# A change to a kernel

A Trainium2 kernel in raw Bass. Each change is traced through the code before it is run; then its result is given, and at the end why.

## The inputs

From the reference program:

~~~python
D_MODEL = 1024
BATCH = 1
SEQ = 256
DEPTH = 2
CTX_LEN = 256
GRID_W = 64
N_HEADS = 8
QK_NOPE = 64
QK_ROPE = 32
QK_DIM = QK_NOPE + QK_ROPE
V_DIM = 64
Q_LORA = 384
KV_LORA = 256
ROPE_BASE = 10000.0
Q_BLOCK = 128
ATTN_W = N_HEADS * V_DIM
ATTN_SCALE = QK_DIM ** -0.5
POOL_WINDOWS = (2, 4, 8, 16)
POOL_GROUPS = 4
POOL_GC = 128
POOL_W = POOL_GROUPS * POOL_GC
FFT_GROUPS = 4
FFT_GC = 128
FFT_W = FFT_GROUPS * FFT_GC
N_BRANCH = 3
OFF_Q = 0
OFF_KV = OFF_Q + Q_LORA
OFF_KR = OFF_KV + KV_LORA
OFF_POOL = OFF_KR + QK_ROPE
OFF_FFT = OFF_POOL + POOL_W
OFF_GATE = OFF_FFT + FFT_W
IN_COLS = OFF_GATE + N_BRANCH * D_MODEL
D_FF = 2816
N_EXPERTS = 8
TOP_K = 2
D_FF_EXPERT = 2816
N_DENSE = (DEPTH + 1) // 2
N_MOE = DEPTH // 2
EPS = 1e-6
kernel_name = "hybrid_mla_pool_fourier_moe_dit"
_drawn_inputs = setup_inputs
def setup_inputs(seed: int = 0) -> dict:
    key = jax.random.key(seed)
    ks = iter(jax.random.split(key, 40))
    D = D_MODEL
    def nrm(shape, scale):
        return jax.random.normal(next(ks), shape, jnp.float32) * scale
    def gain(shape):
        return 1.0 + nrm(shape, 0.02)
    return {
        'x': nrm((BATCH, SEQ, D), 1.0),
        'c': nrm((BATCH, D), 1.0),
        'ctx': nrm((BATCH, CTX_LEN, D), 1.0),
        'c_ctx': nrm((D,), 1.0),
        'w_mod': nrm((DEPTH, D, 6 * D), 0.5 * D ** -0.5),
        'b_mod': nrm((DEPTH, 6 * D), 0.02),
        'g_norm1': gain((DEPTH, D)),
        'w_in': nrm((DEPTH, D, IN_COLS), D ** -0.5),
        'b_gate': nrm((DEPTH, N_BRANCH * D), 0.02),
        'g_q': gain((DEPTH, Q_LORA)),
        'w_uq': nrm((DEPTH, Q_LORA, N_HEADS, QK_DIM), Q_LORA ** -0.5),
        'g_kv': gain((DEPTH, KV_LORA)),
        'w_ukv': nrm((DEPTH, KV_LORA, N_HEADS, QK_NOPE + V_DIM), KV_LORA ** -0.5),
        'w_pool': nrm((DEPTH, POOL_GROUPS, POOL_GC, POOL_GC), POOL_GC ** -0.5),
        's_pool': 1.0 + nrm((DEPTH, POOL_W), 0.1),
        'w_oa': nrm((DEPTH, ATTN_W, D), ATTN_W ** -0.5),
        'w_ob': nrm((DEPTH, POOL_W, D), POOL_W ** -0.5),
        'w_oc': nrm((DEPTH, FFT_W, D), FFT_W ** -0.5),
        'w_out': nrm((DEPTH, D, D), D ** -0.5),
        'g_norm2': gain((DEPTH, D)),
        'ffn_w1': nrm((N_DENSE, D, D_FF), D ** -0.5),
        'ffn_w3': nrm((N_DENSE, D, D_FF), D ** -0.5),
        'ffn_w2': nrm((N_DENSE, D_FF, D), D_FF ** -0.5),
        'moe_router': nrm((N_MOE, D, N_EXPERTS), D ** -0.5),
        'moe_bias': nrm((N_MOE, N_EXPERTS), 0.01),
        'moe_w1': nrm((N_MOE, N_EXPERTS, D, D_FF_EXPERT), D ** -0.5),
        'moe_w3': nrm((N_MOE, N_EXPERTS, D, D_FF_EXPERT), D ** -0.5),
        'moe_w2': nrm((N_MOE, N_EXPERTS, D_FF_EXPERT, D), D_FF_EXPERT ** -0.5),
        'g_final': gain((D,)),
    }
def setup_inputs(seed=0):
    import zlib
    import numpy as np
    out = dict(_drawn_inputs(seed))
    spreads = {}
    factors = {'ctx': 3.38,
     'g_norm1': 5.706,
     'b_gate': 8.0,
     'g_q': 8.0,
     'g_kv': 8.0,
     'g_norm2': 3.626,
     'moe_bias': 3.604,
     'g_final': 2.732}
    for name, (base, spread) in spreads.items():
        noise = np.random.default_rng([zlib.crc32(name.encode()), seed]).standard_normal(out[name].shape)
        drawn = base * np.exp(spread * noise) if base else spread * noise
        out[name] = __import__('jax').numpy.asarray(drawn.astype(out[name].dtype))
    for name, factor in factors.items():
        out[name] = (out[name] * factor).astype(out[name].dtype)
    return out
~~~

## The kernel

This version passes the check below. Parts that the changes do not touch are left out, as marked.

~~~python
import concourse.bass as bass
from concourse import mybir
from concourse.alu_op_type import AluOpType as ALU
ACT = mybir.ActivationFunctionType
F32 = mybir.dt.float32
F32R = mybir.dt.float32r
I32 = mybir.dt.int32
U32 = mybir.dt.uint32
AX = mybir.AxisListType.X
P = 128
D = 1024
KD = D // P
SEQ = 256
T = 2 * SEQ
# ... lines 15 to 20 left out
Q_LORA = 384
KV_LORA = 256
KQ = Q_LORA // P
KKV = KV_LORA // P
SCALE = float(QK) ** -0.5
GROUPS = 4
PAD = 8
PW = SEQ + 2 * PAD
BRANCH_W = 512
KB = BRANCH_W // P
# ... lines 31 to 36 left out
SPLIT_BLOCKS = 16
DIRECT_BLOCKS = 8
STAGE = 11
SPLIT = 3
# ... lines 41 to 48 stand in the diff
UP_FIRST = 12
DOWN = [list(range(UP_FIRST)), list(range(UP_FIRST, NF))]
USLOTS = UP_FIRST
CW = 256
# ... lines 53 to 57 left out
LINE = 512
# ... lines 59 to 64 left out
    for layer in range(DEPTH):
# ... lines 66 to 76 left out
        self.first, self.step, at, ends = {}, {}, 0, set()
# ... lines 78 to 94 left out
    def tile(self, *key):
        return self.number[self.first[key + ("end",)]]
# ... lines 97 to 100 left out
EARLY_MODS = 2 * KD
# ... lines 102 to 124 left out
def direct_stream():
    out = []
    for layer in range(DEPTH):
        out += [("pool", layer), ("v", layer), ("head", layer, 0)]
        for h in range(HEADS):
            if h % 2 == 1 and h + 1 < HEADS:
                out.append(("head", layer, (h + 1) // 2))
            out.append(("proj", layer, h))
        out += [("proj", layer, n) for n in range(HEADS, NM // 2)]
    return out
# ... lines 135 to 141 stand in the diff
    "t_full": _ITEMS, "pT": _ITEMS, "pv": _ITEMS, "br_a": 2 * HEADS,
    "gate": KD * BRANCHES, "o_full": KD * BRANCHES, "o_used": KD * BRANCHES, "y_add": 2 * KD,
    "y_hi": KD, "y_lo": KD, "x_mix": KD,
}
# ... lines 146 to 160 left out
def load_order(walk, direct_at):
    out, seen = [], set()
    def add(item):
# ... lines 164 to 166 left out
    def tile(*key):
        for u in range(walk.first[key] // SPLIT_BLOCKS, walk.first[key + ("end",)] // SPLIT_BLOCKS + 1):
            add(("s", u))
    for layer in range(DEPTH):
# ... lines 171 to 192 left out
def build(nc, A):
# ... lines 194 to 198 left out
    class Region:
        def __init__(self, at):
            self.at = at
        def line(self):
            self.at = -(-self.at // LINE) * LINE
        def take(self, name, shape, dtype=F32):
            size = 4
            for n in shape[1:]:
                size *= n
            if size >= LINE:
                self.line()
            t = nc.alloc_sbuf_tensor_at(name, shape, dtype, offset=self.at)
            self.at = -(-(self.at + size) // 32) * 32
            assert self.at <= end, (name, self.at - end)
            return t
    fixed = Region(base)
# ... lines 215 to 219 left out
    before = fixed.take("before", [P, P])
# ... lines 221 to 223 left out
    mod = fixed.take("mod", [P, DEPTH, 2, MODS])
    b_mod = fixed.take("b_mod", [P, DEPTH, MODS])
    gains = fixed.take("gains", [P, 2 * DEPTH + 1, KD])
    coef = fixed.take("coef", [P, 2 * DEPTH, 2, KD])
    b_gate = fixed.take("b_gate", [P, DEPTH, BRANCHES * KD])
    half_b = fixed.take("half_b", [P, DEPTH, BRANCHES * KD])
    s_pool = fixed.take("s_pool", [P, DEPTH, GROUPS])
    g_q = fixed.take("g_q", [P, DEPTH, KQ])
    g_kv = fixed.take("g_kv", [P, DEPTH, KKV])
    router = fixed.take("router", [P, KD, EXPERTS])
# ... lines 234 to 239 stand in the diff
    stage = dense.take("stage", [P, DENSE_STAGE, SPLIT_BLOCKS * P])
    whi = dense.take("whi", [P, DENSE_SPLIT, SPLIT_BLOCKS, P], F32R)
    wlo = dense.take("wlo", [P, DENSE_SPLIT, SPLIT_BLOCKS, P], F32R)
    wlo_last = dense.at - SPLIT_BLOCKS * P * 4
    dw_at = dense.at
    dw = dense.take("dw", [P, DIRECT, DIRECT_BLOCKS, P])
    gw_at = dense.at
    gw = dense.take("gw", [P, 2, D])
    crow_at = dense.at
    crow = dense.take("crow", [P, 2, D])
    aside = Region(gw_at)
    qT = aside.take("qT", [P, 2, T])
    prob = aside.take("prob", [P, 2, T])
    pT = aside.take("pT", [P, 2, T])
    v_a = aside.take("v_a", [P, 2, HEADS * VD])
    assert aside.at == dense.at
# ... lines 256 to 263 stand in the diff
    on_tables.line()
    rt_at = on_tables.at
    rt = on_tables.take("rt", [P, T])
    assert on_tables.at <= dense.at
    mw_a = Region(dense.at).take("mw_a", [P, EARLY_UNITS // 2, 2, GC])
    h_hi = dense.take("h_hi", [P, KD, T], F32R)
    h_lo_at = dense.at
    h_lo = dense.take("h_lo", [P, KD, T], F32R)
    free = dense.at
    mixer = Region(free)
    br_at = mixer.at
    br = mixer.take("br", [P, BRANCHES, KB, T])
    fg = Region(free + KB * T * 4).take("fg", [P, 2, 2 * SEQ])
    pkv = mixer.take("pkv", [P, KKV, T])
    pq = mixer.take("pq", [P, KQ, T])
# ... lines 279 to 289 stand in the diff
    ym_hi = Region(free + KB * T * 4).take("ym_hi", [P, KD, T], F32R)
    nr = Region(free)
    var = nr.take("var", [P, T // P])
    std = nr.take("std", [P, T // P])
# ... lines 294 to 297 left out
    sq_between = Region(h_lo_at).take("sq_between", [P, 3, T])
# ... lines 299 to 355 left out
    ps = [nc.alloc_psum_tensor(f"ps{b}", [P, 512], F32) for b in range(8)]
# ... lines 357 to 360 left out
    def S(name):
        if name not in sems:
            sems[name] = nc.alloc_semaphore(name)
        return sems[name]
# ... lines 365 to 373 left out
    def c0(layer):
        return 0 if layer == 0 else SEQ
    def streams(layer):
        return (0, 1) if layer == 0 else (1,)
    def tile_c0(layer, j):
        return 0 if TILES[j] in ("kv0", "kv1", "kr") else c0(layer)
# ... lines 380 to 394 left out
    def earlier(name, layer):
        return FIRST_LAYER[name] if layer else 0
# ... lines 397 to 402 left out
    def nth(tag):
        return [t for t, _ in norms].index(tag)
# ... lines 405 to 414 left out
    TABLES = 8
# ... lines 416 to 421 left out
    def _(sp):
# ... lines 423 to 427 left out
        tables = [
# ... lines 429 to 459 left out
        for at, (kind, n) in enumerate(load_order(walk, direct_at)):
# ... lines 461 to 492 left out
    def _(act):
# ... lines 494 to 516 left out
        def root(tag, first):
            n = T - first
            act.wait_ge(S("norm_var"), nth(tag) + 1)
            act.activation(std[:, 0:n // P], var[:, 0:n // P], ACT.Sqrt).then_inc(S("norm_std"), 1)
        def norm(tag, first):
# ... lines 522 to 534 left out
            def hi(k):
                act.wait_ge(S("norm_hf"), scaled(tag, k))
                if shared(tag, k):
                    act.wait_ge(S("norm_hf2"), KD // 2 * nth(tag) + k // 2 + 1)
                act.activation(h_hi[:, k, first:T], hslot(k, n), ACT.Copy).then_inc(S("norm_hhi"), 1)
            if tag == "n1_0":
                act.wait_ge(S("first_coef"), 2)
            else:
                act.wait_ge(S("norm_coef"), 2 * nth(tag) + 2)
            for k in range(KD):
# ... lines 545 to 550 left out
                act.wait_ge(S("norm_nt"), KD * nth(tag) + k + 1)
                if k >= slots:
                    act.wait_ge(S("norm_hlo"), KD * nth(tag) + k - slots + 1)
# ... lines 554 to 560 left out
        def row_copy(g):
            act.wait_ge(S("mod_rows"), g + 1)
            act.activation(m_rows[:, g * GC:(g + 1) * GC], ps[2 + g][:, :], ACT.Copy).then_inc(S("m_rows"), 1)
# ... lines 564 to 568 left out
        for layer in range(DEPTH):
            lc = c0(layer)
# ... lines 571 to 580 left out
            for j, name in enumerate(TILES):
                split_hi(walk.units_up_to("in", layer, j) + 1)
                if name == "kr":
                    continue
                a = tile_c0(layer, j)
                act.wait_ge(S("walked"), walk.tile("in", layer, j))
                src = ps[j % 2][:, 0:T - a]
                if name.startswith("kv"):
                    dst = pkv[:, int(name[2]), a:T]
# ... lines 590 to 596 stand in the diff
                    dst = pool_in[:, int(name[4]), a // SEQ:2, PAD:PAD + SEQ]
                    src = src.rearrange("p (s t) -> p s t", t=SEQ)
                act.activation(dst, src, ACT.Copy).then_inc(S("in_evac"), 1)
                if name == "q2":
                    for i in range(KKV + KQ):
                        s0 = 0 if i < KKV else lc
                        if i == 0:
                            act.wait_ge(S("in_evac"), earlier("in_evac", layer) + 5)
                        if i >= 2:
# ... lines 606 to 617 stand in the diff
                act.activation(fg[:, n % 2, :], ps[2 + n % 2][:, :], ACT.Copy).then_inc(S("fg"), 1)
            for g in range(GROUPS):
                act.wait_ge(S("pool_full"), earlier("pool_full", layer) + g + 1)
                act.activation(br[:, 1, g, lc:T], ps[4 + g % 2][:, 0:T - lc], ACT.Copy,
                               scale=s_pool[:, layer, g:g + 1]).then_inc(S("br_b"), 1)
            def query_rows(h):
                act.wait_ge(S("qk_full"), qk_full(layer, "q", h))
                at = head_at(h)[0]
                act.activation(qT[at:at + NOPE, h % 2, lc:T], ps[7][at:at + NOPE, 0:T - lc], ACT.Copy).then_inc(S("qk_rows"), 1)
            def key_rows(h):
                act.wait_ge(S("qk_full"), qk_full(layer, "k", h))
                if h < 2:
                    act.wait_ge(S("kr"), earlier("kr", layer) + 6)
                at = head_at(h)[0]
                act.activation(kT[at:at + NOPE, h % 2, :], ps[7][at:at + NOPE, :], ACT.Copy).then_inc(S("qk_rows"), 1)
            for t in range(T // P):
# ... lines 634 to 636 left out
                act.activation(v_rows(t), ps[2 + t % 2][:, :], ACT.Copy).then_inc(S("v_sb"), 1)
            todo = items(layer)
# ... lines 639 to 647 left out
            def probs_t(n):
# ... lines 649 to 652 left out
                act.activation(pT[:, n % 2, 0:keys], ps[4 + n % 2][:, 0:keys], ACT.Copy).then_inc(S("pT"), 1)
# ... lines 654 to 681 left out
            def merged_hi(j):
                act.wait_ge(S("y_add"), earlier("y_add", layer) + KD + j + 1)
                act.activation(ym_hi[:, j, lc:T], yacc[:, j, lc:T], ACT.Copy, scale=0.5).then_inc(S("y_hi"), 1)
# ... lines 685 to 695 left out
            if layer == 0:
                def hidden_hi(i):
# ... lines 698 to 700 left out
                    act.activation(u_hi[:, i % USLOTS, :], fu[:, i % 2, :], ACT.Copy).then_inc(S("u_hi"), 1)
                for half, ks in enumerate(DOWN):
                    for i in ks:
                        split_hi(walk.units_up_to("upu", i) + 1)
                        act.wait_ge(S("walked"), walk.tile("upg", i))
                        if i == 0:
                            act.wait_ge(S("norm_hlo"), KD * nth("n2_0") + KD)
# ... lines 708 to 716 left out
        for n in range(4):
            act.wait_ge(S("ht_full"), n + 1)
            act.activation(htok_hi[:, n % 2, n // 2 * 512:n // 2 * 512 + 512], ps[n % 3][:, :], ACT.Copy).then_inc(S("htok_hi"), 1)
        act.sem_inc(S("e_used"), SPLIT)
        def experts(p):
            used = S("e_used")
            def hi(v0, w):
                act.wait_ge(S(f"e_in{w % STAGE}"), passed("e_in", p) + v0 * 16 + 16 * (w // STAGE + 1))
                act.wait_ge(used, passed("e_used", p) + v0 * STAGE + (w + 1))
                act.activation(ehi[:, w % SPLIT, :], estage[:, w % STAGE, :], ACT.Copy).then_inc(S("e_hi_done"), 1)
            def gathered_rows(e, x):
                for f in range(2):
                    act.wait_ge(S("ga_full"), passed("ga_full", p) + e * 2 + (2 * x + f + 1))
                    act.activation(xrow[:, f * 512:f * 512 + 512], ps[5 + f][:, :], ACT.Copy).then_inc(S("xrow"), 1)
# ... lines 731 to 801 left out
        def last_rows_hi(tag):
            act.wait_ge(S("e_used"), SPLIT + MOE_UNITS)
            slot = w_slot[:, (EXPERTS - 1) % 2:(EXPERTS - 1) % 2 + 1]
# ... lines 805 to 817 left out
    def _(dve):
# ... lines 819 to 843 left out
        def norm(tag, first):
# ... lines 845 to 856 left out
            def lo(k):
                dve.wait_ge(S("norm_hhi"), KD * nth(tag) + k + 1)
                dve.tensor_tensor(h_lo[:, k, first:T], hslot(k, n), h_hi[:, k, first:T], ALU.subtract)\
                    .then_inc(S("norm_hlo"), 1)
            layer, i = int(tag[3]), int(tag[1]) - 1
            def second_half(k):
                if k >= 4:
                    dve.wait_ge(S("norm_hlo"), KD * nth(tag) + k - 3)
                dve.wait_ge(S("norm_nt"), KD * nth(tag) + k + 1)
                dve.tensor_scalar(hslot(k, n)[:, SEQ:T], nt[:, k % 2, SEQ:T], coef[:, 2 * layer + i, 1, k:k + 1],
                                  mod[:, layer, 1, 3 * i * KD + k:3 * i * KD + k + 1], ALU.mult, ALU.add).then_inc(S("norm_hf2"), 1)
            for k in range(KD):
# ... lines 869 to 873 left out
                if k >= 2:
                    dve.wait_ge(S("norm_hf"), scaled(tag, k - 2))
                    if shared(tag, k):
                        dve.wait_ge(S("norm_hf2"), KD // 2 * nth(tag) + (k - 1) // 2)
                dve.tensor_tensor(nt[:, k % 2, 0:n], xT[:, k, first:T], ps[6][:, 0:n], ALU.mult).then_inc(S("norm_nt"), 1)
# ... lines 879 to 895 left out
        def early_mods(half):
            dve.wait_ge(S("mod_turned"), 2 * half + 2)
            cols = slice(GT * half, GT * half + GT)
            rows = ps[7][:, 0:2 * EARLY_MODS].rearrange("p (i j s) -> p i j s", s=2, i=2)
            bias = b_mod[:, 0, 0:EARLY_MODS].rearrange("p (i j) -> p i j", i=2)
            for s in (0, 1):
                to = mod[:, 0, s, 0:EARLY_MODS].rearrange("p (i j) -> p i j", i=2)
                dve.tensor_tensor(to[:, :, cols], rows[:, :, cols, s], bias[:, :, cols], ALU.add).then_inc(S("mods"), 1)
            dve.wait_ge(S("mods"), 2 * half + 2)
            for s in (0, 1):
                dve.scalar_tensor_tensor(coef[:, 0, s, cols], mod[:, 0, s, KD + GT * half:KD + GT * half + GT], 1.0, gains[:, 0, cols],
                                         ALU.add, ALU.mult).then_inc(S("norm_coef" if half else "first_coef"), 1)
        def mods(layer, first, last):
            dve.wait_ge(S("mod_unit"), unit[0])
            for s in (0, 1):
                upto = min(last, 2 * KD) if layer == 1 and s == 0 else last
                dve.tensor_tensor(mod[:, layer, s, first:upto], mod[:, layer, s, first:upto], b_mod[:, layer, first:upto],
                                  ALU.add).then_inc(S("mods"), 1)
        unit = [0]
        def cond_rows(times):
            dve.wait_ge(S("crow_t"), times)
            dve.scalar_tensor_tensor(crow[:, :, :], crow[:, :, :], 1.0, gw[:, :, :], ALU.add, ALU.mult).then_inc(S("crow"), 1)
            dve.wait_ge(S("crow"), times)
        def mod_units(*key):
            for _ in range(mod_plan().get(key, 0)):
                u = unit[0]
                dve.wait_ge(S(f"mod_in{u % 2}"), 16 * (u // 2 + 1))
                rows = gw[:, u % 2, :]
# ... lines 924 to 926 left out
                for s in mod_streams(layer, j):
                    dst = rows if s == 1 else junk[key[0]][:, :]
# ... lines 929 to 936 left out
        dve.tensor_scalar(cond_t[:, :, :], cond[:, :, :], 0.5, None, ALU.mult).then_inc(S("cond"), 1)
# ... lines 938 to 942 left out
        dve.tensor_reduce(pick[:, :], ident[:, :].rearrange("p (j q) -> p q j", q=TILE_W)[:, 0:2, :], AX, ALU.add).then_inc(S("cond"), 1)
# ... lines 944 to 947 left out
        dve.tensor_scalar(half_b[:, :, :], b_gate[:, :, :], 0.5, None, ALU.mult).then_inc(S("half_b"), 1)
        early_mods(0)
        for layer in range(DEPTH):
            lc = c0(layer)
# ... lines 952 to 954 left out
            for j, name in enumerate(TILES):
                split_lo(walk.units_up_to("in", layer, j) + 1)
                if name == "kr":
                    dve.wait_ge(S("walked"), walk.tile("in", layer, j))
                    dve.wait_ge(S("tables"), 16 * TABLES)
                    for to, frm, slot in ((64, 64, 0), (64, 96, 1), (0, 0, 1), (0, 32, 0)):
                        dve.tensor_tensor(kT[to:to + ROPE, slot, :], ps[j % 2][frm:frm + ROPE, :], rope[frm:frm + ROPE, :], ALU.mult)\
                            .then_inc(S("kr"), 1)
                    for to, slot in ((64, 0), (0, 1)):
# ... lines 964 to 983 stand in the diff
                        if i in (0, KKV):
                            dve.wait_ge(S("lrstd"), earlier("lrstd", layer) + (1 if i == 0 else 2))
                        dve.scalar_tensor_tensor(rows, rows, gain, lstd[:, 0 if i < KKV else 1, s0:T], ALU.mult, ALU.mult)\
                            .then_inc(S("lnorm"), 1)
# ... lines 988 to 1001 stand in the diff
                dve.wait_ge(S("qk_full"), qk_full(layer, "q", h))
                to = head_at(h)[1]
                dve.tensor_tensor(qT[to:to + ROPE, h % 2, lc:T], ps[7][to:to + ROPE, 0:T - lc], rope[to:to + ROPE, lc:T], ALU.mult)\
# ... lines 1005 to 1007 left out
                dve.tensor_tensor(rt[to:to + ROPE, lc:T], ps[7][to + ROPE:to + 2 * ROPE, 0:T - lc], rope[to + ROPE:to + 2 * ROPE, lc:T], ALU.mult)\
# ... lines 1009 to 1026 left out
            def head_out(h):
                dve.wait_ge(S("pv"), earlier("pv", layer) + per * (h + 1))
                if h == 0:
                    dve.wait_ge(S("pool_full"), earlier("pool_full", layer) + GROUPS)
                at = h % 2 * 64
                rows = br[at:at + 64, 0, h // 2, lc:T].rearrange("p (a x t) -> p a x t", x=2, t=P)
                for x in range(2):
                    dve.tensor_copy(rows[:, :, x, :], ps[6][64 * x:64 * x + 64, lc // 2:SEQ].rearrange("p (a t) -> p a t", t=P)).then_inc(S("br_a"), 1)
# ... lines 1035 to 1178 left out
        def experts(p):
# ... lines 1180 to 1191 left out
            def gathered_lo(e, x):
                for f in range(2):
                    dve.wait_ge(S("xg_hi"), passed("xg_hi", p) + e * 2 + (2 * x + f + 1))
                    dve.tensor_tensor(xg_lo[:, x % 2, 4 * f:4 * f + 4, :], ps[5 + f][:, :].rearrange("p (k s) -> p k s", s=SLOTS),
                                      xg_hi[:, x % 2, 4 * f:4 * f + 4, :], ALU.subtract).then_inc(S("xg_lo"), 1)
            def hidden_lo(c_, pc):
                dve.wait_ge(S("ehT_hi"), passed("ehT_hi", p) + c_ + (pc + 1))
                dve.tensor_tensor(ehT_lo[:, pc % 2, :, :], ps[2][:, pc % 2 * 256:pc % 2 * 256 + 256].rearrange("p (b s) -> p b s", s=SLOTS),
                                  ehT_hi[:, pc % 2, :, :], ALU.subtract).then_inc(S("ehT_lo"), 1)
            def rows_lo(e, x):
                slot = w_slot[:, (x - 1) % 2:(x - 1) % 2 + 1]
                dve.wait_ge(S("w_slot"), passed("w_slot", p) + e + x)
                for f in range(2):
                    dve.wait_ge(S("y_hi_e"), passed("y_hi_e", p) + e * 2 + (2 * x + f - 1))
                    dve.scalar_tensor_tensor(y_rows[:, 4 + 2 * f:6 + 2 * f, 0:SEQ], ps[3 + f][:, :].rearrange("p (a c) -> p a c", a=2), slot,
                                             y_rows[:, 2 * f:2 * f + 2, 0:SEQ], ALU.mult, ALU.subtract).then_inc(S("y_lo_e"), 1)
            def add_rows(e, x, k4):
                dve.wait_ge(S("sc_full"), passed("sc_full", p) + e * 4 + (4 * x + k4 + 1))
                for i in range(2):
                    kk = 2 * k4 + i
                    dve.scalar_tensor_tensor(xT[:, kk, SEQ:T], ps[5 + k4 % 2][:, i * SEQ:(i + 1) * SEQ],
                                             mod[:, 1, 1, 5 * KD + kk:5 * KD + kk + 1], xT[:, kk, SEQ:T],
                                             ALU.mult, ALU.add).then_inc(S("x_add"), 1)
            def expert(e, v0, c_, x):
                for w, cc, c, kind in expert_steps(x):
# ... lines 1217 to 1224 left out
                    if kind == "gb":
                        dve.wait_ge(S("et"), passed("et", p) + c_ + (cc + 1))
                        dve.tensor_tensor(eu[:, cc % 2, :], et[:, cc % 2, :], ps[cc % 2][:, CW:2 * CW], ALU.mult).then_inc(S("eu"), 1)
# ... lines 1228 to 1261 left out
        def last_rows_lo(tag):
            slot = w_slot[:, (EXPERTS - 1) % 2:(EXPERTS - 1) % 2 + 1]
            for f in range(2):
                dve.wait_ge(S(f"{tag}_hi"), f + 1)
                dve.scalar_tensor_tensor(y_rows[:, 4 + 2 * f:6 + 2 * f, 0:SEQ], ps[3 + f][:, :].rearrange("p (a c) -> p a c", a=2), slot,
                                         y_rows[:, 2 * f:2 * f + 2, 0:SEQ], ALU.mult, ALU.subtract).then_inc(S(f"{tag}_lo"), 1)
        def last_adds(tag):
            for k4 in range(KD // 2):
                dve.wait_ge(S(f"{tag}_sc"), k4 + 1)
                for i in range(2):
                    kk = 2 * k4 + i
                    dve.scalar_tensor_tensor(xT[:, kk, SEQ:T], ps[5 + k4 % 2][:, i * SEQ:(i + 1) * SEQ],
                                             mod[:, 1, 1, 5 * KD + kk:5 * KD + kk + 1], xT[:, kk, SEQ:T],
                                             ALU.mult, ALU.add).then_inc(S(f"{tag}_add"), 1)
# ... lines 1276 to 1285 left out
    def _(pool):
        def load_mods(first, last):
            for u in range(first, last):
                if u >= 2:
# ... lines 1290 to 1314 stand in the diff
                    reach = 1 << a
                    start = (2 << a) - 1
                    dst = win[:, a % 2, s0:2, :]
                    step(pool.tensor_tensor(dst[:, :, start:PW], src[:, :, start:PW], src[:, :, start - reach:PW - reach], ALU.add))
                    src = dst
                at = PAD + (1 << g) - 1
# ... lines 1321 to 1330 stand in the diff
                pool.dma_start(gw[:, :, :], A["cond_rows"]).then_inc(S("cond_rows2"), 16)
                pool.wait_ge(S("crow"), 2)
                load_mods(before_windows, len(MOD_TILES))
    @block.tensor
    def _(pe):
        at = [0]
# ... lines 1337 to 1378 left out
        def added_squares(tag, first):
            pe.wait_ge(S("norm_add"), added(tag, KD - 2))
            sum_squares(tag, first, 0, True, False)
            pe.wait_ge(S("norm_sq"), KD * nth(tag) + KD)
            sum_squares(tag, first, KD - 1, False, True).then_inc(S("norm_ss"), 1)
        def everywhere(tag, first):
            pe.wait_ge(S("norm_diag"), nth(tag) + 1)
# ... lines 1386 to 1402 left out
        for layer in range(DEPTH):
            lc = c0(layer)
            for j, name in enumerate(TILES):
                a = tile_c0(layer, j)
                if j >= 2:
                    if TILES[j - 2] == "kr":
# ... lines 1409 to 1414 stand in the diff
                    if layer == 0 and j == 0 and k == KD // 2:
                        keep_clock(2, 6)
                        early_rows(3)
                        early_turn(2)
                        early_turn(3)
                        keep_clock(2, 12)
                    if j == 0:
# ... lines 1422 to 1428 stand in the diff
                        pe.wait_ge(S("lsq"), earlier("lsq", layer) + i + 1)
                        pe.matmul(ps[6 if i < KKV else 2][:, s0:T], ones[:, :], lsq[:, i % 2, s0:T], start=first, stop=last)\
                            .then_inc(S("lss"), 1)
# ... lines 1432 to 1463 stand in the diff
                pe.wait_ge(S("mixed"), earlier("mixed", layer) + g + 1)
                if g < 2:
# ... lines 1466 to 1477 stand in the diff
                    else:
                        pe.wait_ge(S("qk_rows"), qk_rows(layer, "q", h - 1))
                        pe.wait_ge(S("q_rope"), earlier("q_rope", layer) + 3 * h)
                for i in range(KQ):
                    ins = pe.matmul(ps[7][:, 0:T - lc], dw[:, slot, 4 * (h % 2) + i, :], pq[:, i, lc:T], start=(i == 0), stop=(i == KQ - 1))
                ins.then_inc(S("qk_full"), 1)
            def keys_of(h):
                slot = direct_unit(("head", layer, h // 2))
# ... lines 1486 to 1490 left out
            pe.wait_ge(S("lnorm"), earlier("lnorm", layer) + KKV + KQ)
            queries(0)
            slot = direct_unit(("v", layer))
            pe.wait_ge(S("fg"), earlier("fg", layer) + len(todo))
# ... lines 1495 to 1503 left out
            def scores(n):
                h, q, keys = todo_a[n]
                rows = head_at(h)[2]
                if n % per == 0:
                    pe.wait_ge(S("qk_rows"), qk_rows(layer, "k" if h % 2 == 0 else "q", h))
                    pe.wait_ge(S("q_rope"), earlier("q_rope", layer) + 3 * h + 3)
                    pe.wait_ge(S("kr"), earlier("kr", layer) + 6)
# ... lines 1511 to 1518 left out
            def turn(n):
                _, _, keys = todo_a[n]
                pe.wait_ge(S("pn"), earlier("pn", layer) + n + 1)
                if n < 2:
                    pe.wait_ge(S("br_b"), earlier("br_b", layer) + GROUPS)
# ... lines 1524 to 1541 left out
            def gate_half(m, half):
                if half == 0:
                    if m == 0:
                        pe.wait_ge(S("in_evac"), earlier("in_evac", layer) + NT - 1)
# ... lines 1546 to 1549 left out
            def branch(m):
                b = MERGE[m][1]
                slot = direct_unit(("proj", layer, m // 2))
                if m == 0:
                    pe.wait_ge(S("br_b"), earlier("br_b", layer) + GROUPS)
# ... lines 1555 to 1637 left out
        def rows_by_token(fills):
            for n in fills:
                part, f, t = n // 4, n // 2 % 2, n % 2
# ... lines 1641 to 1646 left out
                src = (h_hi, h_lo)[part][:, :, :].bitcast(F32)
# ... lines 1648 to 1820 left out
        def last_squares(k):
            pe.wait_ge(S("norm_sq"), KD * nth("fin") + k + 1)
# ... lines 1823 to 1839 left out
def _constants():
# ... lines 1841 to 1846 left out
    cos, sin = np.cos(ang), np.sin(ang)
    rope = np.zeros((P, T), np.float32)
    for r in range(ROPE):
        axis, second, f = r // 16, r // 8 % 2, r % 8
        rope[NOPE + r, 0:SEQ] = 1.0
        rope[NOPE + r, SEQ:T] = cos[:, axis, f]
        rope[QK + r, SEQ:T] = sin[:, axis, f] if second else -sin[:, axis, f]
    rope[0:NOPE] = rope[NOPE:P]
    c = np.arange(P)
# ... lines 1856 to 1863 stand in the diff
        right = w - 1 - left
        inv_n[:, g, :] = 1.0 / (np.minimum(t + right + 1, SEQ) - np.maximum(t - left, 0))
    out = {
        "ones": np.ones((P, P)), "ident": np.eye(P), "iota": np.tile(np.arange(P), (P, 1)),
        "before": np.triu(np.ones((P, P)), 1), "rope": rope, "dft_c": dft_c, "dft_l": dft_l, "inv_n": inv_n,
    }
    return {k: np.ascontiguousarray(v, dtype=np.float32) for k, v in out.items()}
def layout(i):
    import numpy as np
# ... lines 1873 to 1881 left out
    def tile_columns(layer, name):
        w = i["w_in"][layer]
        g = int(name[-1]) if name[-1].isdigit() else 0
        if name == "kr":
            kr = w[:, off_kr:off_pool]
            return np.concatenate([kr, kr[:, partner], kr, kr[:, partner]], axis=1)
        at = {"kv": off_kv, "q": 0, "fft": off_fft, "pool": off_pool}[name[:-1]] + g * P
        return w[:, at:at + P]
    split = []
    for key, _ in split_stream():
# ... lines 1892 to 1894 left out
        elif kind == "gate":
            j, br = MERGE[key[2]]
# ... lines 1897 to 1914 left out
        kind, layer = key[0], key[1]
# ... lines 1916 to 1944 left out
    at = np.arange(EXPERTS * CHUNKS)
# ... lines 1946 to 1973 left out
~~~

## The check

Each version is built for the chip and then run in the instruction-level simulator with its race detector on. The run must end, and the outputs must be finite and agree with the reference within bounds. A version can fail by a data race, a semaphore race, a deadlock, NaN or inf, wrong values, a read of memory that it has not written, or a refusal by the build. The simulator fills memory that was never written with NaN and refuses most reads of bytes that still belong to an earlier tile. The race detector takes semaphore waits and drains, with what follows from them, as order. Queue order serves between TensorE's matmuls and transposes, except in the row-tile case below; on another engine it does not order a compute instruction's write after an earlier compute instruction's read, whatever the distance. It also counts as data races, when nothing orders them, two engines on one PSUM bank and 32-partition quadrant, reads included; two matmuls from different row tiles of one tiling mode into one bank and quadrant; and two Pool instructions in which different Q7 cores both read or both write the same 16 partitions, the cores being counted from each operand's start partition. A wait on an engine's compute instruction covers its earlier compute instructions. Most reads of SBUF or PSUM bytes last written under another tensor's name are refused, padding included.

## Change 1, to the kernel above

~~~diff
--- before.py
+++ after.py
@@ -41,8 +41,12 @@
 DIRECT = 3
 DENSE_STAGE = 3
 DENSE_SPLIT = 2
-TILES = ["kv0", "kv1", "kr", "q0", "q1", "q2"] + [f"fft{g}" for g in range(GROUPS)] + [f"pool{g}" for g in range(GROUPS)]
+TILES = ["kv0", "kv1", "kr", "q0", "q1", "q2"] + [f"pool{g}" for g in range(GROUPS)] + [f"fft{g}" for g in range(GROUPS)]
 NT = len(TILES)
+FIRST_FFT = TILES.index("fft0")
+LSS_AT, LVAR_AT, LRSTD_AT, LNORM_AT = 6, 7, (8, 11), (10, 12)
+HALF = SEQ // 2
+EVEN = HALF + 1
 MERGE = [(j, b) for j in range(KD) for b in (1, 2)] + [(j, 0) for j in range(KD)]
 NM = len(MERGE)
 BESIDE = 2 * KD
@@ -135,7 +139,7 @@
 _ITEMS = HEADS * T // P
 FIRST_LAYER = {
     "in_evac": NT - 1, "kr": 6, "zeros": 2, "lsq": KKV + KQ, "lss": KKV + KQ, "lvar": 2, "lstd": 2, "lrstd": 2, "lnorm": KKV + KQ,
-    "fa_full": 2 * GROUPS, "fg": 2 * GROUPS, "fb_full": 2 * GROUPS, "br_c": 2 * GROUPS,
+    "fold": 2 * GROUPS, "fa_full": GROUPS, "fg": GROUPS, "fb_full": GROUPS, "br_f": 3 * GROUPS, "br_c": GROUPS,
     "pads": 1, "win": sum(g + 3 for g in range(GROUPS)), "mixed": GROUPS, "pool_full": GROUPS, "br_b": GROUPS,
     "v_full": T // P, "v_sb": T // P, "qk_full": 3 * HEADS // 2, "qk_rows": 2 * HEADS, "q_rope": 3 * HEADS,
     "s_full": _ITEMS, "max": _ITEMS, "neg_max": _ITEMS, "prob": _ITEMS, "rden": _ITEMS, "pn": _ITEMS,
@@ -234,6 +238,7 @@
     r_bias = fixed.take("r_bias", [P, EXPERTS])
     stat = fixed.take("stat", [P, 4, 4])
     warm = fixed.take("warm", [P, 2])
+    zed = fixed.take("zed", [P, 2 * GROUPS])
     fixed.line()
     phase = fixed.at
     dense = Region(phase)
@@ -256,8 +261,9 @@
     rope = dense.take("rope", [P, T])
     tables_at = dense.at
     dft_c = dense.take("dft_c", [P, 2 * P])
-    dft_l = dense.take("dft_l", [P, 2, 2, SEQ])
+    dft_l = dense.take("dft_l", [P, 2 * SEQ])
     inv_n = dense.take("inv_n", [P, GROUPS, SEQ])
+    dense.at = tables_at + 18 * LINE
     on_tables = Region(tables_at)
     gate = on_tables.take("gate", [P, T])
     gm = on_tables.take("gm", [P, T])
@@ -279,11 +285,10 @@
     kT = mixer.take("kT", [P, 2, T])
     mixer.line()
     early = Region(mixer.at)
-    pf = mixer.take("pf", [P, GROUPS, T])
+    pf = mixer.take("pf", [P, 2, GROUPS, 2, HALF])
     pool_in_at = mixer.at + 96
     pool_in = mixer.take("pool_in", [P, GROUPS, 2, PW])
     win = mixer.take("win", [P, 2, 2, PW])
-    mixed = br
     v_b = early.take("v_b", [P, 2, HEADS * VD])
     ym_lo = Region(early.at).take("ym_lo", [P, KD, T], F32R)
     yacc = early.take("yacc", [P, KD, T])
@@ -590,7 +595,9 @@
                 elif name.startswith("q"):
                     dst = pq[:, int(name[1]), a:T]
                 elif name.startswith("fft"):
-                    dst = pf[:, int(name[3]), a:T]
+                    src = src.rearrange("p (s t) -> p s t", t=SEQ)
+                    act.activation(pf[:, 0, int(name[3]), a // SEQ:2, 0], src[:, :, 0], ACT.Copy)
+                    dst, src = pf[:, 1, int(name[3]), a // SEQ:2, :], src[:, :, HALF:SEQ]
                 else:
                     if name == "pool0":
                         act.wait_ge(S("pads"), earlier("pads", layer) + 1)
@@ -606,12 +613,12 @@
                             act.wait_ge(S("lss"), earlier("lss", layer) + i - 1)
                         rows = pkv[:, i, :] if i < KKV else pq[:, i - KKV, s0:T]
                         act.activation(lsq[:, i % 2, s0:T], rows, ACT.Square).then_inc(S("lsq"), 1)
-                if name == "fft1":
+                if j == LVAR_AT:
                     for i in range(2):
                         act.wait_ge(S("lvar"), earlier("lvar", layer) + i + 1)
                         s0 = (0, lc)[i]
                         act.activation(lstd[:, i, s0:T], lstd[:, i, s0:T], ACT.Sqrt).then_inc(S("lstd"), 1)
-            for n in range(GROUPS * len(streams(layer))):
+            for n in range(GROUPS // 2 * len(streams(layer))):
                 act.wait_ge(S("fa_full"), earlier("fa_full", layer) + n + 1)
                 if n >= 2:
                     act.wait_ge(S("fb_full"), earlier("fb_full", layer) + n - 1)
@@ -964,20 +971,28 @@
                         dve.wait_ge(S("kr"), earlier("kr", layer) + (2 if to else 4))
                         dve.tensor_tensor(kT[to:to + ROPE, slot, :], kT[to:to + ROPE, 0, :], kT[to:to + ROPE, 1, :], ALU.add)\
                             .then_inc(S("kr"), 1)
-                if name == "fft1":
+                if j == LVAR_AT:
                     for i, width in enumerate((KV_LORA, Q_LORA)):
                         s0 = (0, lc)[i]
                         dve.wait_ge(S("lss"), earlier("lss", layer) + (KKV, KKV + KQ)[i])
                         dve.tensor_scalar(lstd[:, i, s0:T], ps[(6, 2)[i]][:, s0:T], 1.0 / width, EPS, ALU.mult, ALU.add)\
                             .then_inc(S("lvar"), 1)
-                if name in ("fft2", "pool1"):
-                    i = 0 if name == "fft2" else 1
+                if j in LRSTD_AT:
+                    i = LRSTD_AT.index(j)
                     s0 = (0, lc)[i]
                     dve.wait_ge(S("lstd"), earlier("lstd", layer) + i + 1)
                     dve.reciprocal(lstd[:, i, s0:T], lstd[:, i, s0:T]).then_inc(S("lrstd"), 1)
-                if name in ("pool0", "pool2"):
+                if name.startswith("fft"):
+                    g = int(name[3])
+                    dve.wait_ge(S("in_evac"), earlier("in_evac", layer) + 5 + GROUPS + g + 1)
+                    rows = ps[j % 2][:, 0:T - lc].rearrange("p (s t) -> p s t", t=SEQ)[:, :, HALF - 1:0:-1]
+                    late = pf[:, 1, g, lc // SEQ:2, 1:HALF]
+                    dve.tensor_tensor(pf[:, 0, g, lc // SEQ:2, 1:HALF], rows, late, ALU.add).then_inc(S("fold"), 1)
+                    dve.wait_ge(S("fold"), earlier("fold", layer) + 2 * g + 1)
+                    dve.tensor_tensor(late, rows, late, ALU.subtract).then_inc(S("fold"), 1)
+                if j in LNORM_AT:
                     dve.wait_ge(S("in_evac"), earlier("in_evac", layer) + 5)
-                    for i in range(KKV) if name == "pool0" else range(KKV, KKV + KQ):
+                    for i in range(KKV) if j == LNORM_AT[0] else range(KKV, KKV + KQ):
                         s0 = 0 if i < KKV else lc
                         rows = pkv[:, i, :] if i < KKV else pq[:, i - KKV, s0:T]
                         gain = g_kv[:, layer, i:i + 1] if i < KKV else g_q[:, layer, i - KKV:i - KKV + 1]
@@ -988,14 +1003,24 @@
                 mod_units("in", layer, j)
             if layer == 0:
                 mods(0, FLUSH_TILES[0], FLUSH_TILES[1])
-            n = 0
-            for s in streams(layer):
-                for g in range(GROUPS):
-                    dve.wait_ge(S("fb_full"), earlier("fb_full", layer) + n + 1)
-                    if n == 0:
-                        dve.wait_ge(S("lnorm"), earlier("lnorm", layer) + KKV + KQ)
-                    dve.tensor_copy(br[:, 2, g, s * SEQ:(s + 1) * SEQ], ps[4 + n % 2][:, 0:SEQ]).then_inc(S("br_c"), 1)
-                    n += 1
+            dve.wait_ge(S("z_full"), layer + 1)
+            dve.tensor_copy(zed[:, 0:GROUPS * len(streams(layer))], ps[7][:, 0:GROUPS * len(streams(layer))]).then_inc(S("zed"), 1)
+            dve.wait_ge(S("zed"), layer + 1)
+            dve.wait_ge(S("lnorm"), earlier("lnorm", layer) + KKV + KQ)
+            todo_f = [(s, g) for s in streams(layer) for g in range(0, GROUPS, 2)]
+            for n, (s, g) in enumerate(todo_f):
+                dve.wait_ge(S("fb_full"), earlier("fb_full", layer) + n + 1)
+                both = ps[4 + n % 2][:, :].rearrange("p (x k) -> p x k", x=2)
+                at = s * SEQ
+                for x in range(2):
+                    z = (g + x) * len(streams(layer)) + s - streams(layer)[0]
+                    dve.scalar_tensor_tensor(br[:, 2, g + x, at:at + EVEN], dft_l[:, SEQ:SEQ + EVEN], zed[:, z:z + 1], both[:, x, 0:EVEN],
+                                             ALU.mult, ALU.add).then_inc(S("br_f"), 1)
+                rows = br[:, 2, g:g + 2, at:at + SEQ]
+                dve.wait_ge(S("br_f"), earlier("br_f", layer) + 3 * n + 2)
+                dve.tensor_tensor(rows[:, :, SEQ - 1:HALF:-1], rows[:, :, 1:HALF], both[:, :, EVEN:SEQ], ALU.add).then_inc(S("br_f"), 1)
+                dve.wait_ge(S("br_f"), earlier("br_f", layer) + 3 * n + 3)
+                dve.tensor_tensor(rows[:, :, 1:HALF], rows[:, :, 1:HALF], both[:, :, EVEN:SEQ], ALU.subtract).then_inc(S("br_c"), 1)
             todo = items(layer)
             per = len(todo) // HEADS
             def head_rope(h):
@@ -1290,25 +1315,27 @@
                     pool.wait_ge(S("mod_unit"), u - 1)
                 pool.dma_start(gw[:, u % 2, :], A["mods"][u]).then_inc(S(f"mod_in{u % 2}"), 16)
         before_windows = flush_units(0)
+        loads_at = {0: (0, 5), 1: (5, 7), 2: (7, before_windows)}
         for layer in range(DEPTH):
             s0 = streams(layer)[0]
-            lc = c0(layer)
+            pool.wait_ge(S("norm_hlo"), KD * nth(f"n1_{layer}") + KD)
+            pool.memset(pool_in[:, :, :, :], 0.0).then_inc(S("pads"), 1)
             if layer == 0:
                 pool.wait_ge(S(f"early_in{EARLY_GROUPS - 1}"), 16 * GROUP_UNITS)
                 pool.wait_ge(S("crow"), 1)
-                load_mods(0, before_windows)
-            pool.wait_ge(S("norm_hlo"), KD * nth(f"n1_{layer}") + KD)
-            pool.memset(pool_in[:, :, :, :], 0.0).then_inc(S("pads"), 1)
             n = [0]
             def step(ins):
                 n[0] += 1
                 ins.then_inc(S("win"), 1)
                 pool.wait_ge(S("win"), earlier("win", layer) + n[0])
-            pool.wait_ge(S("tables"), 16 * TABLES)
-            if layer == 1:
-                pool.wait_ge(S("tables_again"), 16 * 3)
             for g in range(GROUPS):
-                pool.wait_ge(S("in_evac"), earlier("in_evac", layer) + 5 + GROUPS + g + 1)
+                if layer == 0 and g in loads_at:
+                    load_mods(*loads_at[g])
+                if g == 0:
+                    pool.wait_ge(S("tables"), 16 * TABLES)
+                    if layer == 1:
+                        pool.wait_ge(S("tables_again"), 16 * 3)
+                pool.wait_ge(S("in_evac"), earlier("in_evac", layer) + 5 + g + 1)
                 rows = pool_in[:, g, s0:2, :]
                 src = rows
                 for a in range(g + 1):
@@ -1321,10 +1348,8 @@
                 dst = win[:, (g + 1) % 2, s0:2, 0:SEQ]
                 for s in range(s0, 2):
                     step(pool.tensor_tensor(win[:, (g + 1) % 2, s, 0:SEQ], win[:, g % 2, s, at:at + SEQ], inv_n[:, g, :], ALU.mult))
-                if g == 0:
-                    pool.wait_ge(S("lnorm"), earlier("lnorm", layer) + KKV + KQ)
-                pool.tensor_tensor(mixed[:, 0, g, lc:T].rearrange("p (s t) -> p s t", t=SEQ), dst, rows[:, :, PAD:PAD + SEQ], ALU.subtract)\
-                    .then_inc(S("mixed"), 1)
+                middle = rows[:, :, PAD:PAD + SEQ]
+                pool.tensor_tensor(middle, dst, middle, ALU.subtract).then_inc(S("mixed"), 1)
                 pool.wait_ge(S("mixed"), earlier("mixed", layer) + g + 1)
             if layer == 0:
                 pool.wait_ge(S("br_a"), 2 * HEADS)
@@ -1409,6 +1434,8 @@
                         pe.wait_ge(S("kr"), earlier("kr", layer) + 4)
                     else:
                         pe.wait_ge(S("in_evac"), earlier("in_evac", layer) + j - 1 - (1 if j - 2 > 2 else 0))
+                        if j - 2 >= FIRST_FFT:
+                            pe.wait_ge(S("fold"), earlier("fold", layer) + 2 * (j - 2 - FIRST_FFT + 1))
                 for k in range(KD):
                     if layer == 0 and j == 0 and k == KD // 4:
                         early_rows(2)
@@ -1422,7 +1449,7 @@
                         pe.wait_ge(S("norm_hlo"), KD * nth(f"n1_{layer}") + k + 1)
                     for jj in {0: (0, 1), 1: ()}.get(j, (j,)):
                         block_passes(ps[jj % 2][:, 0:T - a], ("in", layer, jj), k, h_hi[:, k, a:T], h_lo[:, k, a:T], k == 0, k == KD - 1)
-                if name == "fft0":
+                if j == LSS_AT:
                     for i in range(KKV + KQ):
                         s0 = 0 if i < KKV else lc
                         first, last = i in (0, KKV), i in (KKV - 1, KKV + KQ - 1)
@@ -1432,32 +1459,39 @@
             pe.wait_ge(S("tables"), 16 * TABLES)
             if layer == 1:
                 pe.wait_ge(S("tables_again"), 16 * 3)
-            todo = [(s, g) for s in streams(layer) for g in range(GROUPS)]
+            todo = [(s, g) for s in streams(layer) for g in range(0, GROUPS, 2)]
             def channels(n):
                 s, g = todo[n]
                 if n == 0:
-                    pe.wait_ge(S("in_evac"), earlier("in_evac", layer) + 5 + GROUPS)
                     pe.wait_ge(S("lvar"), earlier("lvar", layer) + 2)
-                if n >= 2:
+                if n < 2:
+                    pe.wait_ge(S("in_evac"), earlier("in_evac", layer) + 5 + GROUPS + g + 2)
+                    pe.wait_ge(S("fold"), earlier("fold", layer) + 2 * (g + 2))
+                else:
                     pe.wait_ge(S("fg"), earlier("fg", layer) + n - 1)
-                for t in range(2):
-                    c = s * SEQ + t * P
-                    ins = pe.matmul(ps[2 + n % 2][:, t * 256:t * 256 + 256], pf[:, g, c:c + P], dft_c[:, :], start=True, stop=True)
+                for x in range(2):
+                    for part in range(2):
+                        at = x * 256 + part * P
+                        ins = pe.matmul(ps[2 + n % 2][:, at:at + P], pf[:, part, g + x, s, :], dft_c[:, part * P:(part + 1) * P], start=True, stop=True)
                 ins.then_inc(S("fa_full"), 1)
+            def middle_token():
+                n = GROUPS * len(streams(layer))
+                pe.matmul(ps[7][:, 0:n], dft_c[:, 0:P], pf[:, 1, :, streams(layer)[0]:2, 0], start=True, stop=True).then_inc(S("z_full"), 1)
             def tokens(n):
                 pe.wait_ge(S("fg"), earlier("fg", layer) + n + 1)
                 if n >= 2:
                     pe.wait_ge(S("br_c"), earlier("br_c", layer) + n - 1)
-                for t in range(2):
-                    for part in range(2):
-                        c = t * 256 + part * P
-                        ins = pe.matmul(ps[4 + n % 2][:, 0:SEQ], fg[:, n % 2, c:c + P], dft_l[:, t, part, :],
-                                        start=(t == 0 and part == 0), stop=(t == 1 and part == 1))
+                for x in range(2):
+                    o = ps[4 + n % 2][:, x * 256:x * 256 + 256]
+                    pe.matmul(o[:, 0:EVEN], fg[:, n % 2, x * 256:x * 256 + P], dft_l[:, 0:EVEN], start=True, stop=True)
+                    ins = pe.matmul(o[:, EVEN:SEQ], fg[:, n % 2, x * 256 + P:x * 256 + 2 * P], dft_l[:, EVEN:SEQ], start=True, stop=True)
                 ins.then_inc(S("fb_full"), 1)
             channels(0)
             for n in range(len(todo)):
                 if n + 1 < len(todo):
                     channels(n + 1)
+                if n == 0:
+                    middle_token()
                 tokens(n)
             slot = direct_unit(("pool", layer))
             for g in range(GROUPS):
@@ -1466,12 +1500,13 @@
                     pe.wait_ge(S("br_c"), earlier("br_c", layer) + len(todo))
                 else:
                     pe.wait_ge(S("br_b"), earlier("br_b", layer) + g - 1)
-                pe.matmul(ps[4 + g % 2][:, 0:T - lc], dw[:, slot, g, :], mixed[:, 0, g, lc:T], start=True, stop=True)\
+                pe.matmul(ps[4 + g % 2][:, 0:T - lc], dw[:, slot, g, :], pool_in[:, g, lc // SEQ:2, PAD:PAD + SEQ], start=True, stop=True)\
                     .then_inc(S("pool_full"), 1)
             def queries(h):
                 slot = direct_unit(("head", layer, h // 2))
                 if h == 0:
                     pe.wait_ge(S("mods"), 6)
+                    pe.wait_ge(S("zed"), layer + 1)
                 else:
                     if h % 2 == 1:
                         pe.wait_ge(S("qk_rows"), qk_rows(layer, "k", h))
@@ -1856,8 +1891,8 @@
     a = 2 * np.pi * np.outer(c, c) / P
     dft_c = np.concatenate([np.cos(a), np.sin(a)], axis=1) / np.sqrt(P)
     b = 2 * np.pi * np.outer(t, t) / SEQ
-    dft_l = np.stack([np.cos(b), -np.sin(b)], axis=1) / np.sqrt(SEQ)
-    dft_l = dft_l.reshape(2, P, 2, SEQ).transpose(1, 0, 2, 3)
+    back = np.append(0, np.arange(HALF - 1, 0, -1))
+    dft_l = np.concatenate([np.cos(b)[back, :EVEN], np.sin(b)[back, 1:HALF], np.tile(np.cos(np.pi * t), (HALF, 1))], axis=1) / np.sqrt(SEQ)
     inv_n = np.zeros((P, GROUPS, SEQ), np.float32)
     for g, w in enumerate((2, 4, 8, 16)):
         left = w // 2
~~~

### Trace

1. The diff, in order.
- `TILES`: pool tiles become j=6..9, fft tiles j=10..13. New index constants; `EVEN`=129, `HALF`=128.
- `FIRST_LAYER`: new `fold` 8, `fa_full`/`fg`/`fb_full`/`br_c` 4, `br_f` 12.
- SBUF: `zed` [P,8]; `dft_l` [P,512]; `dense.at` pinned; `pf` [P,2,4,2,128]; `mixed` removed.
- ACT: split fft evacuation, index tests, half as many `fg` copies.
- DVE: index tests, `fold`, the `zed` copy, `br_f`/`br_c` from banks 4 and 5.
- Pool: `pads` first, loads split by `loads_at`, in-place `middle`.
- PE: `fold` waits, paired `channels`/`tokens`, `middle_token` in bank 7, pool matmul from `pool_in`, `zed` wait.
- Constants: `dft_l`.

2. Indices. The old names fft0, fft1, fft2, pool0, pool1, pool2 stood at 6, 7, 8, 10, 11, 12. The new constants are 6, 7, (8,11), (10,12), so the low-rank norm keeps its schedule.

3. Space. The old tables take 1024+4096+4096=9216 bytes, exactly 18*512. The new ones take 1024+2048+4096=7168, and the pin keeps later addresses. `pf` is 2*4*2*128*4=8192 bytes, as before. `zed` adds 32 bytes to `fixed`, at most one line after rounding. The limit is not printed, and growth is small.

4. Does an fft evacuation give the right halves? For layer 0, `src[:, :, 0]` is [P,2] into `pf[:,0,g,0:2,0]`, and `src[:, :, 128:256]` goes to part 1. Layer 1 has s=1 only. The first copy has no increment, but the second's `in_evac` covers it. DVE waits 5+4+g+1, which is exactly fft g after five low-rank and four pool evacuations.

5. Fold values. `HALF - 1:0:-1` gives 127..1, 127 elements, matching `1:HALF`. At m, part 0 becomes x(128-m)+x(128+m), and part 1 becomes x(128-m)-x(128+m). The second instruction waits 2g+1, so overwriting `late` follows the first one's read. Part 1 at m=0 keeps x(128). Each takes one PSUM input, which VectorE may read.

6. Tables. `back` is [0,127,...,1], so row m is token 128-m. Cosine columns number 129, sine 127, the alternating row 256: total 512. Sine row 0 is zero, so x(128) drops out of the odd part. The `zed` term adds x(128)*cos(pi k), with the same 1/sqrt(256) scale.

7. Are outputs assembled with the right signs? The real part wants cosine-cosine minus sine-sine. E(k) is written to columns 0..128. Columns 255..129 receive E(k)+O(k), k=1..127, then columns 1..127 receive E(k)-O(k). The waits 3n+2 and 3n+3 match two plus one `br_f` increments per n; n=3 in layer 0 ends at 12, equal to `FIRST_LAYER`. Only one SBUF and one PSUM tensor enter each.

8. Banks 4 and 5: `tokens(2)` waits `br_c` 1, the last reader of n=0. Banks 2 and 3: `channels(2)` waits `fg` 1. `channels(0)` keeps `lvar` 2 for bank 2. Every matmul there starts and stops by itself, so cleared written bits of neighbours do not matter, by the Trainium skill's PSUM page.

9. Banks 0 and 1 now have DVE as second reader. PE at j=12 waits `in_evac` and `fold` 2; at j=13, `fold` 4. The next use of bank 0 is the gates, whose printed wait names only `in_evac`. Is bank 1 still read by fold of fft3? `channels(1)` has g=2 and waits `fold` 8 in both layers, and stands before attention on PE. That closes it.

10. Bank 7 in `middle_token` has no `mods` wait. Do `early_mods` reads race it? The preceding `channels(1)` waited `fold` 8, a DVE increment later on DVE's queue than the first-norm work, and a wait on an engine's compute instruction covers its earlier compute instructions. `in_evac` covers ACT likewise. The right side is [P,4,ns], so z=g*ns+s-s0, matching DVE's index: 7 for g=3,s=1; in layer 1, 0..3. `queries(0)` waits `zed` before reusing the bank. Rewriting `zed` in layer 1 follows waits on `br_f`, which cover its readers.

11. `pool_in` in place. Each window instruction is waited through `step`, so rows' reads are complete before `middle` is written. PE waits `mixed`. Pads are not read afterwards. Could an alias overwrite while PE reads? `v_b` is 4 KiB inside `pf`, and ACT writes it after `v_full`, later on PE than all channels. `yacc` reaches `pool_in`, but branch work waits `br_b` 4, after `pool_full` 4. The next `memset` follows layer 1's norm.

12. `br` aliases. `fg` sits over branch 1; ACT writes there after `pool_full`, whose matmul waited `br_c` for all n. The removed Pool `lnorm` wait belonged to writes in `br`, which Pool no longer makes; DVE keeps its own before `br`.

13. `dft_l` is now read by DVE. Its arrival is carried by `fb_full`, since PE waited `tables` and, in layer 1, `tables_again`. `rt` and `gm` overlay tables; PE's `br_c` and `mixed` waits precede `queries(0)` and so all their writers. The SP line loading `dft_l` is left out, so its indexing rank cannot be checked.

14. Can Pool and DVE lock? ACT needs `pads` at j=6; Pool now clears before any load, needing only the norm. Units 0..4 load before the first window, 5..6 after pool0, the rest after pool1. DVE would hang if unit 5 or unit 7 were consumed too early. `mod_plan` is left out. Load u waits `mod_unit` u-1, which the previous consumption supplies. No printed line shows a cycle.

15. Split-slot cycle from `fold`: DVE waits ACT's evacuation j after finishing low halves up to one unit beyond j, and PE's tile j needs no more. No cycle appears.

16. No fault is found in the printed lines. The riskiest access is `middle_token` in bank 7, closed by `fold` 8 in `channels(1)`. The remaining risks are the unseen load plan, which could hang, and the unseen table operands. The forecast is a pass.

Verdict before the run: it passes the check (chance of passing: 77 in 100).

### Result

The version passed the check. It also gave the right result on a Trainium2 chip.

## Why change 1 passed

A near version failed with a data race:

~~~text
PsumBankConflict: PSUM bank conflict (core 0): Activation READ(ps2) and the earlier PE WRITE(ps2) both use PSUM bank 2, partitions 0-31, and nothing orders them: the earlier instruction is PE instruction #474 and engine Activation is only synchronized with PE instructions through #472.
Prior Instruction I-9777 :  PE Matmult out=[dt.float32@ps2_set+384:[[512, 128], [1, 128]]] in=[dt.float32@dft_c_83_set+128:[[256, 128], [1, 128]], dt.float32@pf_97_set+1280:[[2048, 128], [1, 128]]] start_tensor_calc=True stop_tensor_calc=True tile_size=(128, 128) tile_position=(0, 0)  update:S[fa_full]++1
[cut]
~~~

From that version to this one (the hunks that bear on the fault; 6 others are left out):

~~~diff
--- before.py
+++ after.py
@@ -620,9 +619,9 @@
                         s0 = (0, lc)[i]
                         act.activation(lstd[:, i, s0:T], lstd[:, i, s0:T], ACT.Sqrt).then_inc(S("lstd"), 1)
-            for n in range(GROUPS * len(streams(layer))):
+            for n in range(GROUPS // 2 * len(streams(layer))):
                 act.wait_ge(S("fa_full"), earlier("fa_full", layer) + n + 1)
-                if n >= FG:
-                    act.wait_ge(S("fb_full"), earlier("fb_full", layer) + n - FG + 1)
-                act.activation(fg[:, n % FG, :], ps[2 + n % FG // 2][:, n % 2 * 256:n % 2 * 256 + 256], ACT.Copy).then_inc(S("fg"), 1)
+                if n >= 2:
+                    act.wait_ge(S("fb_full"), earlier("fb_full", layer) + n - 1)
+                act.activation(fg[:, n % 2, :], ps[2 + n % 2][:, :], ACT.Copy).then_inc(S("fg"), 1)
             for g in range(GROUPS):
                 act.wait_ge(S("pool_full"), earlier("pool_full", layer) + g + 1)
@@ -1461,17 +1460,18 @@
             if layer == 1:
                 pe.wait_ge(S("tables_again"), 16 * 3)
-            todo = [(s, g) for s in streams(layer) for g in range(GROUPS)]
+            todo = [(s, g) for s in streams(layer) for g in range(0, GROUPS, 2)]
             def channels(n):
                 s, g = todo[n]
                 if n == 0:
                     pe.wait_ge(S("lvar"), earlier("lvar", layer) + 2)
-                if n < GROUPS:
-                    pe.wait_ge(S("in_evac"), earlier("in_evac", layer) + 5 + GROUPS + g + 1)
-                    pe.wait_ge(S("fold"), earlier("fold", layer) + 2 * (g + 1))
-                if n >= FG:
-                    pe.wait_ge(S("fg"), earlier("fg", layer) + n - FG + 1)
-                for part in range(2):
-                    at = n % 2 * 256 + part * P
-                    ins = pe.matmul(ps[2 + n % FG // 2][:, at:at + P], pf[:, part, g, s, :], dft_c[:, part * P:(part + 1) * P], start=True, stop=True)
+                if n < 2:
+                    pe.wait_ge(S("in_evac"), earlier("in_evac", layer) + 5 + GROUPS + g + 2)
+                    pe.wait_ge(S("fold"), earlier("fold", layer) + 2 * (g + 2))
+                else:
+                    pe.wait_ge(S("fg"), earlier("fg", layer) + n - 1)
+                for x in range(2):
+                    for part in range(2):
+                        at = x * 256 + part * P
+                        ins = pe.matmul(ps[2 + n % 2][:, at:at + P], pf[:, part, g + x, s, :], dft_c[:, part * P:(part + 1) * P], start=True, stop=True)
                 ins.then_inc(S("fa_full"), 1)
             def middle_token():
~~~

The easiest break is ACT reading a `channels` bank while PE still writes it. Each item here fills one whole bank: four matmuls go to `ps[2 + n % 2]`, only the last increments `fa_full`, and ACT waits `earlier("fa_full", layer) + n + 1` before its single copy. Item 1 uses bank 3. Item 2 returns to bank 2 only after `pe.wait_ge(S("fg"), earlier("fg", layer) + n - 1)`, value 1 in layer 0.

The near version used `ps[2 + n % FG // 2]`, so items 0 and 1 shared bank 2 by halves. The reported write is `ps2_set+384` with `pf_97_set+1280`: 256+128, and 1024+256, hence item 1, group 1, part 1, stream 0. The read is likely ACT's copy of item 0, released by `fa_full` 1. PE's only wait on `fg` in `channels`, under `if n >= FG`, did not cover item 1. Disjoint columns do not help: the message and the Trainium skill's PSUM page both make bank and 32-partition quadrant the unit, reads included.

The output banks follow the same scheme: `fb_full` comes on the last matmul of the pair, and `br_c` precedes reuse. The simulator and chip runs both passed.

The trace in hindsight. The forecast was right. Step 8 came nearest: `channels(2)` does wait `fg` 1, and `tokens(2)` waits `br_c` 1. It covered reuse but left out the read side, that `fa_full` comes on the fourth matmul of a bank and that item 1 goes to bank 3. One detail of step 6 is false: `back` starts with 0, so table row 0 is token 0, and only rows 1 to 127 are token 128-m. Its conclusion stands, since part 0 at m=0 holds x(0) and sine row 0 is zero. Recounted: tables 9216 and 7168 bytes, `fold` 8 for g=2, `br_f` 12 at n=3, z=7 for g=3, s=1. Steps 13 and 14 rested on left-out lines, the table loads and `mod_plan`, and step 3 on an unprinted limit. Step 15 argued the absence of a cycle thinly. The result settles these doubts: space, table operands, the load plan and deadlock.

To carry over. When a change packs several small matmul outputs into one PSUM bank, check that the reader waits for the last matmul into that bank and that the next matmul there waits for the reader, whatever columns each uses.
